# A change to a kernel

A Trainium2 kernel in raw Bass. Each change is traced through the code before it is run; then its result is given, and at the end why.

## The inputs

From the reference program:

~~~python
D_MODEL = 1024
BATCH = 1
SEQ = 256
DEPTH = 2
GRID_W = 64
CTX_LEN = 256
CHUNK = 64
GLA_HEADS = 4
GLA_DK = 64
GLA_DV = 128
GLA_GATE_RANK = 16
GLA_GATE_TAU = 16.0
ATT_Q_HEADS = 8
ATT_KV_HEADS = 2
ATT_HEAD_DIM = 64
ATT_GROUP = ATT_Q_HEADS // ATT_KV_HEADS
ROPE_AXIS_DIM = ATT_HEAD_DIM // 2
ROPE_THETA = 10000.0
Q_BLOCK = 128
HGRN_HEADS = 8
HGRN_DF = 128
HGRN_DV = D_MODEL // HGRN_HEADS
D_FF = ((8 * D_MODEL + 3 * 256 - 1) // (3 * 256)) * 256
EVEN_SIZES = (GLA_HEADS * GLA_DK, GLA_HEADS * GLA_DK, GLA_HEADS * GLA_DV, GLA_HEADS * GLA_DV, 2 * GLA_GATE_RANK,
              ATT_Q_HEADS * ATT_HEAD_DIM, ATT_KV_HEADS * ATT_HEAD_DIM, ATT_KV_HEADS * ATT_HEAD_DIM)
ODD_SIZES = (HGRN_HEADS * HGRN_DF,) * 3 + (HGRN_HEADS * HGRN_DV,) * 2
EVEN_MIX = GLA_HEADS * GLA_DV + ATT_Q_HEADS * ATT_HEAD_DIM
ODD_MIX = HGRN_HEADS * HGRN_DV
N_HEADS = 16
N_KV_HEADS = 4
HEAD_DIM = D_MODEL // N_HEADS
GROUP = N_HEADS // N_KV_HEADS
ROT_DIM = HEAD_DIM // 4
TOP_K = 2
def setup_inputs(seed=0):
    out = dict(first_inputs(seed))
    for name, value in second_inputs(seed + 1).items():
        if name != "x":
            out[name + "_2"] = value
    return out
def setup_inputs(seed=0):
    import zlib
    import numpy as np
    out = dict(_drawn_inputs(seed))
    spreads = {}
    factors = {'gla_b_gate': 4.051,
     'gla_out_norm': 10.73,
     'att_q_norm': 8.0,
     'att_k_norm': 8.0,
     'hgrn_lower_bounds': 7.287,
     'hgrn_out_norm': 14.629,
     'sinks_2': 8.0,
     'norm_post_mix': 3.277,
     'norm_pre_ffn': 2.768,
     'norm_post_ffn': 3.286}
    for name, (base, spread) in spreads.items():
        noise = np.random.default_rng([zlib.crc32(name.encode()), seed]).standard_normal(out[name].shape)
        drawn = base * np.exp(spread * noise) if base else spread * noise
        out[name] = jnp.asarray(drawn.astype(out[name].dtype))
    for name, factor in factors.items():
        out[name] = (out[name] * factor).astype(out[name].dtype)
    return out
~~~

## The kernel

This version passes the check below. Parts that the changes do not touch are left out, as marked.

~~~python
from contextlib import ExitStack
import numpy as np
import concourse.bass as bass
from concourse import mybir
F32 = mybir.dt.float32
I32 = mybir.dt.int32
U32 = mybir.dt.uint32
ALU = mybir.AluOpType
ACT = mybir.ActivationFunctionType
AX = mybir.AxisListType
P = 128
D = 1024
KD = D // P
CTX_TILES = (0, 1)
LAT_TILES = (2, 3)
ALL_TILES = CTX_TILES + LAT_TILES
START = 16
SLOTS = 3
SLOT = 7168
EPS_RMS = 1e-6
EPS_LN = 1e-5
LEVELS = (64, 32, 16, 8, 4, 2, 1)
NL = 1 + len(LEVELS)
ATT_D = 64
NEG = -1e30
C_IDENT = 0
# ... lines 27 to 30 left out
C_MISC = C_TRI + P
C_BASE = C_MISC + P
# ... lines 33 to 39 left out
def constants():
# ... lines 41 to 57 left out
    for d in range(2):
        sums = np.zeros((NL, P, P), np.float32)
        masks = np.zeros((NL, P, P), np.float32)
        sums[0] = (t <= x) if d == 0 else (t >= x)
# ... lines 62 to 90 left out
        self.handle, self.owner, self.base = handle, owner, START
    def at(self, n):
        return self.base + n
    def passed(self, n):
        self.base += n
class Chain:
    def __init__(self, handle):
        self.handle, self.n = handle, 0
# ... lines 99 to 102 left out
class Ring:
    def __init__(self, loaded, free):
        self.loaded, self.free, self.pos = loaded, free, 0
    def slot(self, j):
        return (self.pos + j) % SLOTS
    def round(self, j):
        return (self.pos + j) // SLOTS
def program(nc, a, out):
# ... lines 111 to 115 left out
    def sb(cx, name, shape, dt=F32):
        return cx.enter_context(nc.sbuf_tensor(unique(name), shape, dt))
    def pb(cx, name, shape, dt=F32):
        return cx.enter_context(nc.psum_tensor(unique(name), shape, dt))
    sem = lambda name: root.enter_context(nc.semaphore(name))
    signals = []
    def signal(name, owner):
        s = Signal(sem(name), owner)
        signals.append(s)
        return s
# ... lines 126 to 132 stand in the diff
    ring_buf = sb(root, "ring_buf", [P, SLOTS, SLOT])
    X = sb(root, "X", [P, 4, D])
    hT = sb(root, "hT", [P, KD, 4 * P])
    const = sb(root, "const", [P, C_BASE])
    scT = sb(root, "scT", [P, KD, 32])
    mod_gain = sb(root, "mod_gain", [P, 2, 2, KD, 2])
    mod_shift = sb(root, "mod_shift", [P, 2, 2, KD, 2])
    mod_lines = sb(root, "mod_lines", [P, 2, 2, 512])
    ident = const[:, C_IDENT:C_IDENT + P]
    ones = const[:, C_ONES:C_ONES + P]
    sel = lambda r, n, at=0: const[at:at + n, C_SEL + r * P:C_SEL + (r + 1) * P]
    half_power = const[:, C_MISC:C_MISC + 1]
    block = root.enter_context(nc.Block())
    link_a = lambda ins: act_chain.link(nc.scalar, ins)
# ... lines 147 to 154 stand in the diff
            for s, _ in under_way:
                eng.wait_ge(s[0], s[1])
# ... lines 157 to 172 left out
    def slot_view(j, rows, width):
        return ring_buf[:, ring.slot(j), 0:rows * width].rearrange("p (k n) -> p k n", k=rows)
    def stream(sp, j, src, turn=0):
        rows, width = src.shape[1], src.shape[2]
        sp.wait_ge(ring_free[ring.slot(j)].handle, START + ring.round(j) + turn)
        sp.dma_start(slot_view(j, rows, width), src).then_inc(ring_loaded[ring.slot(j)], 16)
    def await_item(pe, j, turn=0):
        pe.wait_ge(ring_loaded[ring.slot(j)], 16 * (ring.round(j) + 1) + 16 * turn)
    def free_item(j):
        nc.tensor.drain().then_inc(ring_free[ring.slot(j)].handle, 1)
    def by_rows(w):
        return w.rearrange("(k p) n -> p k n", p=P)
    s_norm = {n: signal(n, o) for n, o in (
        ("norm_sums", "scalar"), ("norm_rstd", "gpsimd"), ("norm_scaled", "vector"), ("norm_psum", "tensor"),
# ... lines 187 to 190 left out
        ("lin_psum", "tensor"), ("lin_taken_a", "scalar"), ("lin_taken_v", "vector"))}
    class ColumnsAhead:
        def __init__(self, bank, width, tile):
            self.bank, self.width, self.tile = bank, width, tile
        def part(self, item, ks):
            view = slot_view(item, KD, self.width)
# ... lines 197 to 200 left out
        def between(self, pe, seam, item):
            await_item(pe, item)
            seam.columns_made(pe, 0, 0)
            self.part(item, range(KD // 2))
        def early(self, pe, seam):
            seam.columns_made(pe, 0, 1, after=1)
            self.part(0, range(KD // 2, KD)).then_inc(s_lin["lin_psum"].handle, 1)
        def whole(self, pe):
            await_item(pe, 0)
            for k in ("ple_out_a", "ple_out_v"):
                pe.wait_ge(s_ple[k].handle, s_ple[k].at(-1))
            self.part(0, range(KD)).then_inc(s_lin["lin_psum"].handle, 1)
    def linear(w, tiles, take, cuts, banks, parts=KD, behind=None):
        with ExitStack() as cx:
            ps = banks
            S = s_lin
            groups = [(j, t, lo + o, min(lo + o + step, hi), o) for j, (lo, hi, step) in enumerate(cuts)
# ... lines 218 to 223 left out
            def _(pe):
                for n, (j, t, lo, hi, o) in enumerate(groups):
                    if n == 0 or groups[n - 1][0] != j:
                        await_item(pe, j)
# ... lines 228 to 231 left out
                    view = slot_view(j, parts, cuts[j][1] - cuts[j][0])
# ... lines 233 to 235 left out
                    mm.then_inc(S["lin_psum"].handle, 1)
# ... lines 237 to 239 left out
            def _(act):
                for n, (j, t, lo, hi, o) in enumerate(groups):
                    if n % 2 == 0:
                        act.wait_ge(S["lin_psum"].handle, S["lin_psum"].at(n + 1))
# ... lines 244 to 279 left out
        def attach(self, gates, turned, made, room, y_done, in_psum=True):
# ... lines 281 to 331 left out
                    nc.gpsimd.tensor_tensor(r, r, half_power, ALU.pow).then_inc(s_norm["norm_rstd"].handle, 1)
# ... lines 333 to 386 left out
        def columns_made(self, pe, i, half, after=0):
            out = s_norm["norm_out_a"] if half == 0 else s_norm["norm_out_v"]
            pe.wait_ge(out.handle, out.at(i + 1 - after * len(self.tiles)))
        def passed(self):
            n = len(self.tiles)
            s_post["post_gate"].passed(1)
            s_post["post_sums"].passed(n), s_post["post_added"].passed(2 * n), s_post["post_rstd"].passed(n)
            if self.following is not None:
                s_norm["norm_sums"].passed(2 * n), s_norm["norm_rstd"].passed(n), s_norm["norm_scaled"].passed(2 * n)
            for k in ("norm_psum", "norm_out_a", "norm_out_v"):
                s_norm[k].passed(n)
# ... lines 398 to 407 left out
    def project(w, tiles, Y, seam, pairs, of=lambda k, t: hT[:, k, t * P:(t + 1) * P], begun=None, ahead=None, early=None,
                following=None, first_made=False):
# ... lines 410 to 503 left out
    def feed_forward(w_gate, w_up, w_down, cuts, tiles, Y, seam, pairs, late=lambda dve: None,
                     beside=None, ahead=None, following=None):
        nt, wide, first_col = len(tiles), len(tiles) * P, tiles[0] * P
        nb = [(hi - lo) // P for lo, hi in cuts]
        at = [sum(nb[:j]) for j in range(len(cuts))]
# ... lines 509 to 536 left out
                def product(ps, view, i, lo=0):
                    for k in range(KD):
                        mm = nc.tensor.matmul(ps[:, lo:wide], view[:, k, i * P:(i + 1) * P],
                                              hT[:, k, first_col + lo:first_col + wide], start=k == 0, stop=k == KD - 1)
                    return mm
# ... lines 542 to 653 left out
    GH, GK, GV, RANK = 4, 64, 128, 16
    O_Q, O_K, O_V, O_G, O_Z = 0, 256, 512, 1024, 1536
    O_AQ, O_AK, O_AV, O_END = 1568, 2080, 2208, 2336
# ... lines 657 to 928 left out
    def attend(A, q_col, k_col, v_col, kv_heads, q_tiles, room_T, made, mask=None, sinks=None, scale=1.0):
# ... lines 930 to 943 left out
        with ExitStack() as cx:
# ... lines 945 to 959 left out
            def _(pe):
                def stage(r):
                    kv, kind, b = rounds[r]
                    if r > 0:
                        before = ready_of[rounds[r - 1][1]]
# ... lines 965 to 990 left out
                def turned(u):
                    pe.wait_ge(S["att_shares"].handle, S["att_shares"].at(u + 1))
                    pe.wait_ge(S["att_T_ready_a"].handle, S["att_T_ready_a"].at(u))
                    pe.wait_ge(S["att_T_ready_v"].handle, S["att_T_ready_v"].at(u))
                    for h in range(2):
                        for k in range(len(keys_of(u))):
                            mm = nc.tensor.transpose(ps_t[:, h, k, :], probs[:, u % 2, h, k * P:(k + 1) * P], ident)
                    mm.then_inc(S["att_turned"].handle, 1)
# ... lines 999 to 1020 left out
            def _(act):
# ... lines 1022 to 1027 left out
                def softmax(u):
# ... lines 1029 to 1031 left out
                    src, sign = (ps_s[u % 2], 1.0) if mask is None else (masked[:, u % 2, :, :], -1.0)
# ... lines 1033 to 1058 left out
            def _(dve):
# ... lines 1060 to 1063 left out
                def maxima(u):
# ... lines 1065 to 1067 left out
                    src = ps_s[u % 2][:, :, 0:nk]
# ... lines 1069 to 1072 left out
                    first = [3.0e38, 3.0e38]
                    if sinks is not None:
                        own = minus[:, 4 * kv + 2 * p:4 * kv + 2 * p + 2]
                        first = [own[:, h:h + 1] for h in range(2)]
# ... lines 1077 to 1115 left out
    s_qk = {n: signal(n, o) for n, o in (("qk_squares", "vector"), ("qk_rstd", "gpsimd"))}
    s_open = {n: signal(n, o) for n, o in (
# ... lines 1118 to 1124 stand in the diff
        QK_TILES = LAT_TILES + CTX_TILES
        groups = [(j, t, lo + o, min(lo + o + step, hi), o) for j, (lo, hi, step) in enumerate(cuts)
                  for t in (QK_TILES if j == 1 else ALL_TILES) for o in range(0, hi - lo, step)]
        ng, pieces = len(groups), 40
# ... lines 1129 to 1132 left out
        with ExitStack() as cx:
            cond = sb(cx, "cond", [16, P])
# ... lines 1135 to 1137 left out
            gains = sb(cx, "mod_gains", [P, 3, 512])
            line0 = sb(cx, "mod_line0", [P, 512])
# ... lines 1140 to 1146 stand in the diff
            ps_gate = pb(cx, "ps_gate", [P, 512])
            gla_w = sb(cx, "gla_w", [RANK + 1, 2, GH * GK])
# ... lines 1149 to 1151 left out
            tails = [ring_buf[:, ring.slot(3 + j), KD * 512:SLOT] for j in range(2)]
            zT = tails[0][0:RANK + 1, 0:1024].rearrange("r (t d n) -> r t d n", t=4, d=2)
            gate = tails[0][:, 1024:3072].rearrange("p (t n) -> p t n", t=4)
            mag = tails[1][:, 256:1280].rearrange("p (b n) -> p b n", b=2)
            sq = A[:, 3, 0:heads * ATT_D]
# ... lines 1157 to 1163 stand in the diff
            S, N, L = s_open, s_norm, s_lin
            piece_src = lambda m: by_rows(a["mod_w"][layer_of(1 + m // 8)])[
                :, m % 8, kind_of(1 + m // 8) * 2048:(kind_of(1 + m // 8) + 1) * 2048]
            def counters(owner):
                def _(eng):
                    for x in signals:
                        if x.owner == owner:
                            eng.sem_inc(x.handle, START)
# ... lines 1172 to 1174 left out
            def take_input(eng, n):
                j, t, lo, hi, o = groups[n]
                return copy_on(eng, A[:, t, lo:hi], ps_lin[:, n % 4, 0:hi - lo])
            def finished(n):
                before = 0 if n == 0 else done_after[n - 1]
                return [q for q in range(1, 6) if before < 8 * q <= done_after[n]]
# ... lines 1181 to 1187 stand in the diff
                    if m >= ROOMS:
                        sp.wait_ge(S["mod_used"].handle, S["mod_used"].at(m + 1 - ROOMS))
                    sp.dma_start(pieces_buf[:, m % ROOMS, :, :].rearrange("p j n -> p (j n)"), piece_src(m))\
                        .then_inc(mod_loaded[m % ROOMS], 16)
# ... lines 1192 to 1204 stand in the diff
                nc.tensor.transpose(ps_col[:, 0:16], cond[:, :], ident[0:16, 0:16]).then_inc(S["cond_psum"].handle, 1)
                pe.wait_ge(S["mod_clear"].handle, S["mod_clear"].at(2))
                def strips(ps, w, k):
                    for j in range(4):
# ... lines 1209 to 1214 stand in the diff
                    for k in range(rows):
                        mm = strips(ps_mod[0], lambda x: view[:, k, x * 512:(x + 1) * 512], k0 + k)
# ... lines 1217 to 1227 stand in the diff
                    pe.wait_ge(S["mod_cols_taken"].handle, S["mod_cols_taken"].at(q))
                    for c in range(4):
# ... lines 1230 to 1243 stand in the diff
                    else:
                        pe.wait_ge(G["z_ready"].handle, G["z_ready"].at(1))
                    for t in range(4):
                        mm = nc.tensor.transpose(ps_gate[0:RANK, t * P:(t + 1) * P],
                                                 A[:, t, O_Z + d * RANK:O_Z + (d + 1) * RANK], ident)
                    mm.then_inc(G["z_psum"].handle, 1)
# ... lines 1250 to 1283 stand in the diff
                        for q in finished(n - 1):
                            columns(q)
# ... lines 1286 to 1291 left out
                for q in finished(ng - 1):
# ... lines 1293 to 1316 stand in the diff
                        .then_inc(G["z_ready"].handle, 1)
                def log_gate(act, t):
# ... lines 1319 to 1321 left out
                    nc.scalar.activation(mag[:, t % 2, :], ps_gate[:, :], ACT.Abs).then_inc(G["logit_abs"].handle, 1)
                    act.wait_ge(G["logit_abs"].handle, G["logit_abs"].at(t + 1))
                    link_a(nc.scalar.activation(mag[:, t % 2, :], mag[:, t % 2, :], ACT.Exp, scale=-1.0))
# ... lines 1325 to 1330 stand in the diff
                    take_input(nc.scalar, n).then_inc(L["lin_taken_a"].handle, 1)
                    if n == 8:
                        act.wait_ge(L["lin_taken_a"].handle, L["lin_taken_a"].at(4))
                        act.wait_ge(L["lin_taken_v"].handle, L["lin_taken_v"].at(4))
                        for t in range(4):
                            nc.scalar.activation(A[:, t, O_G:O_Z], A[:, t, O_G:O_Z], ACT.Silu)
# ... lines 1337 to 1344 left out
            def _(pool):
                def lines(q):
# ... lines 1347 to 1350 left out
                    load(pool, "pool", *[
# ... lines 1352 to 1356 left out
                        for j in range(4) if names[j // 2] is not None])
# ... lines 1358 to 1369 stand in the diff
                     (qk_gain[:, 0, :], a["att_q_norm"][0:1, :].partition_broadcast(P)),
                     (qk_gain[:, 1, :], a["att_k_norm"][0:1, :].partition_broadcast(P)))
                pool.sem_inc(loads_ready.handle, 1)
# ... lines 1373 to 1382 left out
            def _(dve):
                nc.vector.memset(bias[:, :, :], 0.0)
                link_v(nc.vector.memset(gains[:, :, :], 1.0))
                nc.vector.sem_inc(S["mod_clear"].handle, 1)
                link_v(nc.vector.memset(scT[:, :, :], 0.0))
                dve.wait_ge(S["cond_psum"].handle, S["cond_psum"].at(1))
                link_v(nc.vector.tensor_copy(scT[:, :, 0:2], ps_col[:, 0:16].rearrange("p (w k) -> p k w", w=2)))
                nc.vector.sem_inc(S["mod_clear"].handle, 1)
                def scaled(i):
                    if i >= 2:
                        dve.wait_ge(N["norm_psum"].handle, N["norm_psum"].at(i - 1))
                    nc.vector.tensor_scalar(xn[:, i % 2, :], X[:, ALL_TILES[i], :], rstd[:, i:i + 1], None, ALU.mult)\
                        .then_inc(N["norm_scaled"].handle, 1)
                def rows(q):
                    if q == 0:
# ... lines 1398 to 1404 stand in the diff
                    nc.vector.sem_inc(S["mod_rows"].handle, 1)
                def take_columns(q):
                    layer, kind = layer_of(q), kind_of(q)
                    dve.wait_ge(S["mod_cols"].handle, S["mod_cols"].at(q + 1))
                    for dst, site, j in (((mod_shift, 0, 0), (mod_gain, 0, 2)), ((mod_shift, 1, 2),),
                                         ((mod_gain, 1, 0),))[kind]:
# ... lines 1411 to 1432 stand in the diff
                        .then_inc(G["logit_low"].handle, 1)
# ... lines 1434 to 1438 left out
                def squares(i):
                    t = QK_TILES[i]
                    dve.wait_ge(L["lin_taken_a"].handle, L["lin_taken_a"].at(5 + i))
                    dve.wait_ge(L["lin_taken_v"].handle, L["lin_taken_v"].at(5 + i))
# ... lines 1443 to 1446 left out
                def normed(i):
# ... lines 1448 to 1456 left out
                    if t in LAT_TILES:
# ... lines 1458 to 1460 left out
                        sin = grid[:, 1, t - 2, :].unsqueeze(1).to_broadcast([P, heads, 32])
# ... lines 1462 to 1467 left out
                for n in range(ng):
# ... lines 1469 to 1474 stand in the diff
                        rows(q)
# ... lines 1476 to 1482 stand in the diff
                        low_gate(0)
# ... lines 1484 to 1501 left out
                    take_columns(q)
# ... lines 1503 to 1514 stand in the diff
        attended = lambda b, t: A[:, t, O_AQ + b * P:O_AQ + (b + 1) * P]
        @block.gpsimd
        def _(pool):
            load(pool, "pool", *T.loads())
            made = ring_buf[:, ring.slot(3), KD * 512 + 1024:KD * 512 + 3072].rearrange("p (t n) -> p t n", t=4)
            for t in range(4):
                link_g(nc.gpsimd.tensor_copy(g[:, t, :, :].rearrange("p d n -> p (d n)"), made[:, t, :]))
            load(pool, "pool", (T.gain, a["gla_out_norm"][0:1, :].partition_broadcast(P)))
            save_gate_rows(pool)
        attend(A, O_AQ, O_AK, O_AV, 2, [(0, (0, 1)), (1, (0, 1)), (2, (0, 1, 2, 3)), (3, (0, 1, 2, 3))],
               lambda cx, nkt: hT[:, 4:8, :].rearrange("p k n -> p (k n)")
               .rearrange("p (b h t n) -> p b h t n", b=2, h=2, t=nkt), attended)
        bank = pb(bank_at, "ps_main", [P, 8, 512])
        pairs = bank_pairs(bank, 4, 6, 0, 2)
# ... lines 1529 to 1535 stand in the diff
            for m, (i, h) in enumerate(order):
# ... lines 1537 to 1543 stand in the diff
    HH = 8
    odd_others = [sem(f"odd_others{j}") for j in range(SLOTS)]
# ... lines 1546 to 1552 left out
    class LowerBounds:
# ... lines 1554 to 1560 left out
        def pool_steps(self, pool):
            load(pool, "pool", (self.lb[:, :], a["hgrn_lower_bounds"][:, 0, :]),
                 (self.lb1[:, :], a["hgrn_lower_bounds"][:, 1, :]))
            pool.sem_inc(loads_ready.handle, 1)
# ... lines 1565 to 1568 left out
            pool.sem_inc(loads_ready.handle, 1)
        def sp_steps(self, sp, h, landed):
            if h == 0:
                sp.wait_ge(loads_ready.handle, loads_ready.at(0))
# ... lines 1573 to 1580 left out
        def dve_steps(self, dve):
            b0, b1, top, inv = self.lb[:, :], self.lb1[:, :], self.top[:, :], self.inv[:, :]
            dve.wait_ge(loads_ready.handle, loads_ready.at(1))
# ... lines 1584 to 1592 left out
            nc.vector.sem_inc(s_odd["bound_ready"].handle, 1)
        def passed(self):
            s_odd["bound_ready"].passed(2), s_odd["bound_exp"].passed(1), loads_ready.passed(2)
    class ForgetsAhead(Following):
        def __init__(self, bank):
            self.bank = bank
        def forget(self, item, t):
            view = slot_view(item, KD, 256)
# ... lines 1601 to 1604 left out
        def between(self, pe, seam, item):
            seam.columns_made(pe, 0, 0)
            seam.columns_made(pe, 0, 1)
            await_item(pe, item)
# ... lines 1609 to 1614 left out
    def odd_mixer(O, bounds, bank):
        w = by_rows(a["odd_w_in"][0])
        col = lambda which, h: w[:, :, bass.ds(h * P + which * D, P)]
        Q, FF, FB, I, OG = range(5)
# ... lines 1619 to 1624 left out
        with ExitStack() as cx:
# ... lines 1626 to 1638 left out
            pairs = {x: flat[x].rearrange("p (b c) -> p b c", c=4) for x in flat}
# ... lines 1640 to 1649 left out
            ks = sb(cx, "hg_k_buf", [P, 2, 4, 256])
# ... lines 1651 to 1657 left out
            rstd = sb(cx, "hg_rstd", [P, 2, 2])
            gain = sb(cx, "hg_gain", [P, P])
            junk = sb(cx, "hg_junk", [P, P])
# ... lines 1661 to 1683 left out
            def _(sp):
                for h in range(HH):
                    for j, parts in enumerate(((FF, FB), (I, OG, Q))):
# ... lines 1687 to 1689 left out
                        view = slot_view(2 * h + j, KD, len(parts) * P)
# ... lines 1691 to 1696 left out
            def _(pool):
# ... lines 1698 to 1702 left out
                def keys(h, d):
# ... lines 1704 to 1706 left out
                    before = kT[:, h % 2, 2 * d:2 * d + 2, :].rearrange("p t n -> p (t n)")
# ... lines 1708 to 1842 left out
                def product(k):
                    pe.wait_ge(s_tr["turn_taken"].handle, s_tr["turn_taken"].at(k // 2 + 1))
                    if k == 0:
                        pe.wait_ge(Z["hg_taken"].handle, Z["hg_taken"].at(len(steps)))
                    for h in range(2):
                        if k == 0:
                            await_item(pe, 2 * HH + h)
                        for i, t in enumerate(LAT_TILES):
                            nc.tensor.matmul(ps_product(i, h), hT[:, k, t * P:(t + 1) * P],
                                             slot_view(2 * HH + h, KD, 512)[:, k, :], start=k == 0, stop=False)
# ... lines 1853 to 2119 left out
    EXPERTS = 8
# ... lines 2121 to 2184 left out
        def passed(self):
            GatedSeam.passed(self)
            for x in s_rot.values():
                x.passed(1)
            loads_ready.passed(2)
# ... lines 2190 to 2214 left out
        def attach(self, gates, turned, made, room, y_done, in_psum=True):
# ... lines 2216 to 2300 left out
        def columns_made(self, pe, i, half, after=0):
# ... lines 2302 to 2312 left out
        def passed(self):
            for k in ("norm_scaled", "norm_psum"):
                s_norm[k].passed(len(self.tiles))
            s_norm["norm_out_a"].passed(3 if self.first_on_act else 2)
            s_norm["norm_out_v"].passed(1 if self.first_on_act else 2)
            s_post["ln_var"].passed(len(self.tiles)), s_post["post_rstd"].passed(len(self.tiles))
            loads_ready.passed(1)
# ... lines 2320 to 2325 left out
    class LayerInputAhead(Following):
        def __init__(self, pair, layer, kept):
            self.pair, self.layer, self.kept = pair, layer, kept
        def part(self, item, ks):
            view = slot_view(item, KD, 512)
# ... lines 2331 to 2346 left out
    def per_layer_input(layer, kept, late, pairs, following):
        tiles, S = LAT_TILES, s_ple
        with ExitStack() as cx:
            G = sb(cx, "ple_gate_buf", [P, 2, D])
            inT = sb(cx, "ple_inT", [P, 2, 2, P])
            ps_gate, ps_proj = ([x.rearrange("p h n -> p (h n)") for x in pairs[n:n + 2]] for n in (0, 2))
            turned = [x.rearrange("p (k n) -> p k n", n=P) for x in ps_gate]
# ... lines 2354 to 2360 left out
            def _(pe):
                for h in range(2):
                    cols = slice(h * 512, (h + 1) * 512)
                    await_item(pe, h)
                    for i, t in enumerate(tiles):
                        view = slot_view(h, KD, 512)
# ... lines 2367 to 2376 left out
                        view = slot_view(2, 2, D)
# ... lines 2378 to 2464 left out
    moe_fetched = sem("moe_fetched")
    moe_rows = nc.dram_tensor("moe_rows", (13 * 96, D), F32, kind="Internal").ap()
    moe_tokens = nc.dram_tensor("moe_tokens", (1 + 2 * P, D), F32, kind="Internal").ap()
# ... lines 2468 to 2474 stand in the diff
    PARTS = 3
    PIECES = [(0, 1024), (1024, 1024), (2048, 1024), (3072, 512)]
# ... lines 2477 to 2495 left out
    def router_product(router, bank):
        def early(pe):
            for i in range(2):
                pe.wait_ge(s_norm["norm_out_a"].handle, s_norm["norm_out_a"].at(i - 1))
                if i == 1:
                    pe.wait_ge(s_norm["norm_out_v"].handle, s_norm["norm_out_v"].at(0))
# ... lines 2502 to 2506 left out
    def projection_ahead(layer):
        def ahead(sp):
            j = -1
            sp.wait_ge(ring_free[ring.slot(j)].handle, START + ring.round(j) + 1)
            sp.dma_start(projection_weights(), by_rows(a["w_ple_proj_2"][layer])).then_inc(proj_loaded, 16)
# ... lines 2512 to 2514 left out
    def experts(Y, kept, layer, seam, ps_g):
        S = s_moe
        with ExitStack() as cx:
# ... lines 2518 to 2530 left out
            slot = sb(cx, "moe_slot", [P, 2, 2, EXPERTS])
# ... lines 2532 to 2538 left out
            table = sb(cx, "moe_table_buf", [1, 2, 16], I32)
# ... lines 2540 to 2568 left out
            L, N = s_ple, s_norm
# ... lines 2570 to 2575 left out
            ps_gate = [ps_y, ps_t[:, :, :].rearrange("p k n -> p (k n)")]
# ... lines 2577 to 2812 left out
                def turned(p, n0, c):
                    pe.wait_ge(S["moe_hidden"].handle, S["moe_hidden"].at(c + 1) + n0)
                    pe.wait_ge(S["moe_hidden_T"].handle, S["moe_hidden_T"].at(c) + n0)
                    if c == NP - 1:
                        pe.wait_ge(S["moe_xg"].handle, S["moe_xg"].at(2) + p)
                    for i in range(PIECES[c][1] // 2 // P):
                        mm = nc.tensor.transpose(ps_t[:, i, :], hid[:, i * P:(i + 1) * P], ident)
                    mm.then_inc(S["moe_turned"].handle, 1)
# ... lines 2821 to 3076 left out
    def rest(bank, bank_at):
        with ExitStack() as cx:
            kept = Kept(cx)
            Y = sb(cx, "Y2", [P, 4, D])
# ... lines 3081 to 3117 left out
        A = sb(cx, "even_A", [P, 4, O_END])
# ... lines 3119 to 3128 left out
    with ExitStack() as cb:
        bounds = LowerBounds(cb)
        with ExitStack() as cx:
            Y = sb(cx, "Y", [P, 4, D])
# ... lines 3133 to 3159 left out
~~~

## The check

Each version is built for the chip and then run in the instruction-level simulator with its race detector on. The run must end, and the outputs must be finite and agree with the reference within bounds. A version can fail by a data race, a semaphore race, a deadlock, NaN or inf, wrong values, a read of memory that it has not written, or a refusal by the build. The simulator fills memory that was never written with NaN and refuses most reads of bytes that still belong to an earlier tile.

## Change 1, to the kernel above

~~~diff
--- before.py
+++ after.py
@@ -126,7 +126,7 @@
     ring_loaded = [sem(f"ring_loaded{s}") for s in range(SLOTS)]
     ring_free = [signal(f"ring_free{s}", "tensor") for s in range(SLOTS)]
     ring = Ring(ring_loaded, ring_free)
-    loads = {q: [[sem(f"loads_{q}{k}"), 0] for k in range(5)] for q in ("act", "pool")}
+    loads = {q: [[sem(f"loads_{q}{k}"), 0] for k in range(n)] for q, n in (("act", 4), ("pool", 5))}
     act_chain, dve_chain, pool_chain = Chain(sem("act_chain")), Chain(sem("dve_chain")), Chain(sem("pool_chain"))
     loads_ready = signal("loads_ready", "gpsimd")
     met = {e: [sem(f"met_{e}"), 0] for e in ("tensor", "scalar", "vector", "gpsimd")}
@@ -147,8 +147,9 @@
     link_v = lambda ins: dve_chain.link(nc.vector, ins)
     link_g = lambda ins: pool_chain.link(nc.gpsimd, ins)
     def load(eng, queue, *pairs):
-        for n in range(0, len(pairs), 5):
-            under_way = list(zip(loads[queue], pairs[n:n + 5]))
+        rooms = len(loads[queue])
+        for n in range(0, len(pairs), rooms):
+            under_way = list(zip(loads[queue], pairs[n:n + rooms]))
             for s, (dst, src) in under_way:
                 s[1] += 16
                 eng.dma_start(dst, src).then_inc(s[0], 16)
@@ -1118,7 +1119,8 @@
         ("cond_silu", "scalar"), ("cond_psum", "tensor"), ("mod_clear", "vector"), ("mod_used", "tensor"),
         ("mod_psum", "tensor"), ("mod_rows", "vector"), ("mod_cols", "tensor"), ("mod_cols_taken", "vector"))}
     ROOMS = 3
-    tokens_loaded = sem("tokens_loaded")
+    tokens_loaded, latents_loaded, half_loaded = sem("tokens_loaded"), sem("latents_loaded"), sem("half_loaded")
+    table_loaded = loads["act"][3]
     mod_loaded = [sem(f"mod_loaded{j}") for j in range(ROOMS)]
     def opening(A):
         cuts = [(896, 1792, 448), (1792, O_END, 272), (0, 896, 448)]
@@ -1140,7 +1142,7 @@
             xn = A[:, 3, 0:2 * D].rearrange("p (b n) -> p b n", b=2)
             sums = sb(cx, "open_sums", [P, 4])
             rstd = sb(cx, "open_rstd", [P, 4])
-            junk = hT[:, 0:2, :].rearrange("p k n -> p (k n)")
+            junk = A[:, 2, 0:D]
             ps_mod = [pb(cx, f"ps_mod{i}", [P, 512]) for i in range(2)]
             ps_col = pb(cx, "ps_col", [P, 512])
             ps_lin = pb(cx, "ps_lin", [P, 4, 512])
@@ -1157,7 +1159,9 @@
             parts = tails[1][:, 1280:1280 + 4 * heads * 32].rearrange("p (j h e) -> p j h e", j=4, e=32)
             G, Q = s_gate, s_qk
             columns_of = ps_col[:, 0:32].rearrange("p (c j w) -> p c j w", c=4, j=4)
-            turned = lambda i: ps_lin[:, i % 2 * 2:i % 2 * 2 + 2, :].rearrange("p b (k n) -> p (b k) n", n=P)
+            turned_half = lambda i, half: (ps_lin[:, 2 * i + half, :] if i < 2 else (ps_gate, ps_mod[0])[half][:, :])\
+                .rearrange("p (k n) -> p k n", n=P)
+            HALF = KD // 2
             strip_rows = const[:, C_MISC + 40:C_MISC + 48]
             one_of = lambda q: const[:, C_MISC + 50 + kind_of(q):C_MISC + 51 + kind_of(q)]
             line = lambda q: line0[:, :] if kind_of(q) == 0 else mod_lines[:, layer_of(q), kind_of(q) - 1, :]
@@ -1181,7 +1185,6 @@
             @block.sync
             def _(sp):
                 sp.dma_start(X[:, 0:2, :], a["ctx"].rearrange("o (t p) d -> p (o t) d", p=P)).then_inc(tokens_loaded, 16)
-                sp.dma_start(X[:, 2:4, :], a["x"].rearrange("o (t p) d -> p (o t) d", p=P)).then_inc(tokens_loaded, 16)
                 for j, (k, rows) in enumerate(first_rows):
                     stream(sp, j, by_rows(a["mod_w"][0])[:, k:k + rows, 0:2048])
                 def piece(m):
@@ -1192,13 +1195,25 @@
                 def weights(j):
                     lo, hi, _ = cuts[j]
                     stream(sp, 3 + j, by_rows(a["even_w_in"][0])[:, :, lo:hi])
-                weights(0)
+                def quarter(x):
+                    lo, hi, _ = cuts[2]
+                    rows = slice(2 * x, 2 * x + 2)
+                    if x == 0:
+                        sp.wait_ge(ring_free[ring.slot(5)].handle, START + ring.round(5))
+                    sp.dma_start(slot_view(5, KD, hi - lo)[:, rows, :], by_rows(a["even_w_in"][0])[:, rows, lo:hi])\
+                        .then_inc(half_loaded if x < 3 else ring_loaded[ring.slot(5)], 16)
+                first = by_rows(a["even_w_in"][0])[:, :, cuts[0][0]:cuts[0][1]]
+                stored = slot_view(3, KD, cuts[0][1] - cuts[0][0])
+                sp.wait_ge(ring_free[ring.slot(3)].handle, START + ring.round(3))
+                sp.dma_start(stored[:, 0:HALF, :], first[:, 0:HALF, :]).then_inc(ring_loaded[ring.slot(3)], 16)
+                sp.dma_start(stored[:, HALF:KD, :], first[:, HALF:KD, :]).then_inc(half_loaded, 16)
+                sp.dma_start(X[:, 2:4, :], a["x"].rearrange("o (t p) d -> p (o t) d", p=P)).then_inc(latents_loaded, 16)
                 for m in range(pieces):
                     piece(m)
                     if m == 5:
                         weights(1)
-                    if m == 13:
-                        weights(2)
+                    if m in (13, 16, 19, 22):
+                        quarter((m - 13) // 3)
             @block.tensor
             def _(pe):
                 pe.wait_ge(S["cond_silu"].handle, S["cond_silu"].at(1))
@@ -1209,6 +1224,15 @@
                         mm = nc.tensor.matmul(ps[32 * j:32 * j + 32, :], scT[:, k, :], w(j), start=k == 0,
                                               stop=k == KD - 1, tile_position=(0, 32 * j))
                     return mm
+                def turn_tile(i):
+                    pe.wait_ge(N["norm_scaled"].handle, N["norm_scaled"].at(i + 1))
+                    if i == 3:
+                        pe.wait_ge(N["norm_out_v"].handle, N["norm_out_v"].at(3))
+                        pe.wait_ge(N["norm_out_a"].handle, N["norm_out_a"].at(3))
+                    for k in range(KD):
+                        mm = nc.tensor.transpose(turned_half(i, k // HALF)[:, k % HALF, :], xn[:, i % 2, k * P:(k + 1) * P],
+                                                 ident)
+                    mm.then_inc(N["norm_psum"].handle, 1)
                 for j, (k0, rows) in enumerate(first_rows):
                     await_item(pe, j)
                     view = slot_view(j, rows, 2048)
@@ -1217,11 +1241,16 @@
                     if j == 2:
                         mm.then_inc(S["mod_psum"].handle, 1)
                     free_item(j)
+                    if j == 1:
+                        turn_tile(0)
+                        turn_tile(1)
                 def piece(m):
                     q, k = 1 + m // 8, m % 8
                     pe.wait_ge(mod_loaded[m % ROOMS], 16 * (m // ROOMS + 1))
                     if k == 0 and q >= 2:
                         pe.wait_ge(S["mod_rows"].handle, S["mod_rows"].at(q - 1))
+                    if k == 0 and q == 2:
+                        pe.wait_ge(N["norm_out_v"].handle, N["norm_out_v"].at(4))
                     strips(ps_mod[q % 2], lambda x: pieces_buf[:, m % ROOMS, x, :], k).then_inc(S["mod_used"].handle, 1)
                 def columns(q):
                     pe.wait_ge(S["mod_rows"].handle, S["mod_rows"].at(q + 1))
@@ -1230,14 +1259,6 @@
                         mm = nc.tensor.matmul(ps_col[:, 8 * c:8 * c + 8], line(q)[:, c * P:(c + 1) * P], strip_rows,
                                               start=True, stop=True)
                     mm.then_inc(S["mod_cols"].handle, 1)
-                def turn_tile(i):
-                    pe.wait_ge(N["norm_scaled"].handle, N["norm_scaled"].at(i + 1))
-                    if i >= 2:
-                        pe.wait_ge(N["norm_out_v"].handle, N["norm_out_v"].at(i - 1))
-                        pe.wait_ge(N["norm_out_a"].handle, N["norm_out_a"].at(i - 1))
-                    for k in range(KD):
-                        mm = nc.tensor.transpose(turned(i)[:, k, :], xn[:, i % 2, k * P:(k + 1) * P], ident)
-                    mm.then_inc(N["norm_psum"].handle, 1)
                 def turn_low_rank(d):
                     if d == 0:
                         pe.wait_ge(L["lin_taken_v"].handle, L["lin_taken_v"].at(5))
@@ -1250,34 +1271,42 @@
                 def logits(t):
                     if t == 0:
                         pe.wait_ge(G["z_ready"].handle, G["z_ready"].at(2))
-                        pe.wait_ge(loads_ready.handle, loads_ready.at(3))
+                        pe.wait_ge(loads_ready.handle, loads_ready.at(2))
                     else:
                         pe.wait_ge(G["logit_abs"].handle, G["logit_abs"].at(t))
                     for d in range(2):
                         mm = nc.tensor.matmul(ps_gate[:, d * 256:(d + 1) * 256], zT[:, t, d, :], gla_w[:, d, :],
                                               start=True, stop=True)
                     mm.then_inc(G["logit_psum"].handle, 1)
-                turn_tile(0)
-                turn_tile(1)
                 columns(0)
-                turn_tile(2)
-                turn_tile(3)
+                def product(n, ks):
+                    j, t, lo, hi, o = groups[n]
+                    view = slot_view(3 + j, KD, cuts[j][1] - cuts[j][0])
+                    for k in ks:
+                        mm = nc.tensor.matmul(ps_lin[:, n % 4, 0:hi - lo], hT[:, k, t * P:(t + 1) * P],
+                                              view[:, k, o:o + hi - lo], start=k == 0, stop=k == KD - 1)
+                    return mm
+                await_item(pe, 3)
+                pe.wait_ge(S["cond_silu"].handle, S["cond_silu"].at(2))
+                product(0, range(1))
+                pe.wait_ge(N["norm_out_a"].handle, N["norm_out_a"].at(1))
+                product(0, range(1, HALF))
+                pe.wait_ge(N["norm_out_v"].handle, N["norm_out_v"].at(1))
+                product(1, range(HALF))
+                pe.wait_ge(half_loaded, 16)
                 for n, (j, t, lo, hi, o) in enumerate(groups):
-                    if n == 0 or groups[n - 1][0] != j:
+                    if n > 0 and groups[n - 1][0] != j:
                         await_item(pe, 3 + j)
+                        if j == 2:
+                            pe.wait_ge(half_loaded, 4 * 16)
                     if j == 0:
-                        pe.wait_ge(N["norm_out_v"].handle, N["norm_out_v"].at(max(t + 1, 3)))
-                        pe.wait_ge(N["norm_out_a"].handle, N["norm_out_a"].at(max(t + 1, 3)))
-                    if n == 2:
-                        pe.wait_ge(N["norm_out_v"].handle, N["norm_out_v"].at(4))
-                        pe.wait_ge(N["norm_out_a"].handle, N["norm_out_a"].at(4))
+                        pe.wait_ge(N["norm_out_v"].handle, N["norm_out_v"].at(t + 1))
+                        pe.wait_ge(N["norm_out_a"].handle, N["norm_out_a"].at(t + 1))
                     reader = L["lin_taken_a"] if n % 2 == 0 else L["lin_taken_v"]
                     pe.wait_ge(reader.handle, reader.at(n // 2 - 1))
-                    view = slot_view(3 + j, KD, cuts[j][1] - cuts[j][0])
-                    for k in range(KD):
-                        mm = nc.tensor.matmul(ps_lin[:, n % 4, 0:hi - lo], hT[:, k, t * P:(t + 1) * P],
-                                              view[:, k, o:o + hi - lo], start=k == 0, stop=k == KD - 1)
-                    mm.then_inc(L["lin_psum"].handle, 1)
+                    product(n, range(HALF if n < 2 else 0, KD)).then_inc(L["lin_psum"].handle, 1)
+                    if n in (1, 2):
+                        turn_tile(n + 1)
                     if n + 1 == ng or groups[n + 1][0] != j:
                         free_item(3 + j)
                     if n > 0:
@@ -1293,24 +1322,39 @@
                     columns(q)
             @block.scalar
             def _(act):
-                load(act, "act", (ident, a["table"][:, C_IDENT:C_IDENT + P]),
-                     (cond[0:8, :], a["c"].rearrange("o (k p) -> (o k) p", p=P)),
-                     (cond[8:16, :], a["c_ctx"].rearrange("(k p) -> k p", p=P)))
+                first = ((cond[0:8, :], a["c"].rearrange("o (k p) -> (o k) p", p=P)),
+                         (cond[8:16, :], a["c_ctx"].rearrange("(k p) -> k p", p=P)),
+                         (ident, a["table"][:, C_IDENT:C_IDENT + P]),
+                         (const[:, P:C_BASE], a["table"][:, P:C_BASE]))
+                for s, (dst, src) in zip(loads["act"], first):
+                    s[1] += 16
+                    act.dma_start(dst, src).then_inc(s[0], 16)
+                for s in loads["act"][0:3]:
+                    act.wait_ge(s[0], 16)
                 nc.scalar.activation(cond[:, :], cond[:, :], ACT.Silu).then_inc(S["cond_silu"].handle, 1)
-                act.wait_ge(tokens_loaded, 32)
-                for i, t in enumerate(ALL_TILES):
-                    nc.scalar.activation(junk, X[:, t, :], ACT.Square, accum_out=sums[:, i:i + 1])\
+                def sum_squares(i):
+                    nc.scalar.activation(junk, X[:, ALL_TILES[i], :], ACT.Square, accum_out=sums[:, i:i + 1])\
                         .then_inc(N["norm_sums"].handle, 1)
                     act.wait_ge(N["norm_sums"].handle, N["norm_sums"].at(i + 1))
-                act.wait_ge(S["mod_cols_taken"].handle, S["mod_cols_taken"].at(1))
-                for i, t in enumerate(ALL_TILES):
+                def modulated(act, i):
                     act.wait_ge(N["norm_psum"].handle, N["norm_psum"].at(i + 1))
-                    w = 0 if t in LAT_TILES else 1
-                    for k in range(KD // 2):
-                        last = nc.scalar.activation(hT[:, k, t * P:(t + 1) * P], turned(i)[:, k, :], ACT.Identity,
+                    t, w = ALL_TILES[i], 0 if ALL_TILES[i] in LAT_TILES else 1
+                    for k in range(HALF):
+                        last = nc.scalar.activation(hT[:, k, t * P:(t + 1) * P], turned_half(i, 0)[:, k, :], ACT.Identity,
                                                     bias=mod_shift[:, 0, 0, k, w:w + 1],
                                                     scale=mod_gain[:, 0, 0, k, w:w + 1])
+                        if i == 0 and k == 0:
+                            last.then_inc(S["cond_silu"].handle, 1)
                     last.then_inc(N["norm_out_a"].handle, 1)
+                act.wait_ge(tokens_loaded, 16)
+                sum_squares(0)
+                sum_squares(1)
+                act.wait_ge(S["mod_cols_taken"].handle, S["mod_cols_taken"].at(1))
+                modulated(act, 0)
+                modulated(act, 1)
+                act.wait_ge(latents_loaded, 16)
+                sum_squares(2)
+                sum_squares(3)
                 def low_rank(act, d):
                     act.wait_ge(G["z_psum"].handle, G["z_psum"].at(d + 1))
                     nc.scalar.activation(zT[0:RANK, :, d, :], ps_gate[0:RANK, :].rearrange("r (t n) -> r t n", t=4), ACT.Copy)\
@@ -1325,6 +1369,10 @@
                     nc.scalar.activation(mag[:, t % 2, :], mag[:, t % 2, :], ACT.Ln, bias=1.0)\
                         .then_inc(G["logit_log"].handle, 1)
                 for n in range(0, ng, 2):
+                    if n == 2:
+                        modulated(act, 2)
+                    if n == 4:
+                        modulated(act, 3)
                     act.wait_ge(L["lin_psum"].handle, L["lin_psum"].at(n + 1))
                     if n == 22:
                         act.wait_ge(Q["qk_squares"].handle, Q["qk_squares"].at(4))
@@ -1358,12 +1406,13 @@
                     pool.sem_inc(loads_ready.handle, 1)
                 pool.wait_ge(S["mod_clear"].handle, S["mod_clear"].at(1))
                 lines(0)
-                load(pool, "pool", (const[:, P:C_BASE], a["table"][:, P:C_BASE]))
-                pool.sem_inc(loads_ready.handle, 1)
-                pool.wait_ge(N["norm_sums"].handle, N["norm_sums"].at(4))
-                link_g(nc.gpsimd.tensor_scalar(rstd[:, :], sums[:, :], 1.0 / D, EPS_RMS, ALU.mult, ALU.add))
-                nc.gpsimd.tensor_tensor(rstd[:, :], rstd[:, :], half_power.to_broadcast([P, 4]), ALU.pow)\
-                    .then_inc(N["norm_rstd"].handle, 1)
+                pool.wait_ge(table_loaded[0], 16)
+                for lo in (0, 2):
+                    pool.wait_ge(N["norm_sums"].handle, N["norm_sums"].at(lo + 2))
+                    r = rstd[:, lo:lo + 2]
+                    link_g(nc.gpsimd.tensor_scalar(r, sums[:, lo:lo + 2], 1.0 / D, EPS_RMS, ALU.mult, ALU.add))
+                    nc.gpsimd.tensor_tensor(r, r, half_power.to_broadcast([P, 2]), ALU.pow)\
+                        .then_inc(N["norm_rstd"].handle, 1)
                 load(pool, "pool", (gla_w[0:RANK, :, :], a["gla_w_gate"][0].rearrange("d r n -> r d n")),
                      (gla_w[RANK:RANK + 1, :, :], a["gla_b_gate"][0:1]),
                      (grid[:, :, :, :].rearrange("p f t n -> p (f t n)"), a["table"][:, C_GRID:C_CAUSAL]),
@@ -1398,7 +1447,7 @@
                         dve.wait_ge(S["mod_psum"].handle, S["mod_psum"].at(1))
                     else:
                         dve.wait_ge(S["mod_used"].handle, S["mod_used"].at(8 * q))
-                    dve.wait_ge(loads_ready.handle, loads_ready.at(q + 2 if q == 0 else q + 3))
+                    dve.wait_ge(loads_ready.handle, loads_ready.at(q + 1 if q == 0 else q + 2))
                     link_v(nc.vector.scalar_tensor_tensor(out=line(q), in0=ps_mod[q % 2][:, :], scalar=one_of(q),
                                                           in1=bias[:, q % 2, :], op0=ALU.add, op1=ALU.add))
                     link_v(nc.vector.tensor_tensor(line(q), line(q), gains[:, kind_of(q), :], ALU.mult))
@@ -1411,22 +1460,26 @@
                         last = nc.vector.tensor_copy(dst[:, layer, site, :, :].rearrange("p (j c) w -> p j c w", j=2),
                                                      columns_of[:, :, j:j + 2, :].rearrange("p c j w -> p j c w"))
                     last.then_inc(S["mod_cols_taken"].handle, 1)
+                def modulated(dve, i):
+                    dve.wait_ge(N["norm_psum"].handle, N["norm_psum"].at(i + 1))
+                    t, w = ALL_TILES[i], 0 if ALL_TILES[i] in LAT_TILES else 1
+                    for k in range(HALF, KD):
+                        last = nc.vector.tensor_scalar(hT[:, k, t * P:(t + 1) * P], turned_half(i, 1)[:, k - HALF, :],
+                                                       mod_gain[:, 0, 0, k, w:w + 1],
+                                                       mod_shift[:, 0, 0, k, w:w + 1], ALU.mult, ALU.add)
+                    last.then_inc(N["norm_out_v"].handle, 1)
                 dve.wait_ge(N["norm_rstd"].handle, N["norm_rstd"].at(1))
                 scaled(0)
                 scaled(1)
+                dve.wait_ge(table_loaded[0], 16)
                 rows(0)
                 take_columns(0)
                 dve.wait_ge(S["mod_cols_taken"].handle, S["mod_cols_taken"].at(1))
-                for i, t in enumerate(ALL_TILES):
-                    if i + 2 < 4:
-                        scaled(i + 2)
-                    dve.wait_ge(N["norm_psum"].handle, N["norm_psum"].at(i + 1))
-                    w = 0 if t in LAT_TILES else 1
-                    for k in range(KD // 2, KD):
-                        last = nc.vector.tensor_scalar(hT[:, k, t * P:(t + 1) * P], turned(i)[:, k, :],
-                                                       mod_gain[:, 0, 0, k, w:w + 1],
-                                                       mod_shift[:, 0, 0, k, w:w + 1], ALU.mult, ALU.add)
-                    last.then_inc(N["norm_out_v"].handle, 1)
+                modulated(dve, 0)
+                modulated(dve, 1)
+                dve.wait_ge(N["norm_rstd"].handle, N["norm_rstd"].at(2))
+                scaled(2)
+                scaled(3)
                 def low_gate(t):
                     dve.wait_ge(G["logit_psum"].handle, G["logit_psum"].at(t + 1))
                     nc.vector.tensor_scalar(gate[:, t, :], ps_gate[:, :], 0.0, None, ALU.min)\
@@ -1469,6 +1522,8 @@
                     if n % 2 == 1:
                         dve.wait_ge(L["lin_psum"].handle, L["lin_psum"].at(n + 1))
                         take_input(nc.vector, n).then_inc(L["lin_taken_v"].handle, 1)
+                    if n in (1, 3):
+                        modulated(dve, 2 + n // 2)
                     for q in finished(n - 1) if n > 0 else []:
                         take_columns(q)
                     for q in finished(n):
@@ -1476,7 +1531,7 @@
                     if n == 7:
                         link_v(nc.vector.memset(zT, 1.0))
                     if n == 9:
-                        dve.wait_ge(loads_ready.handle, loads_ready.at(3))
+                        dve.wait_ge(loads_ready.handle, loads_ready.at(2))
                         link_v(nc.vector.tensor_scalar(qk_gain[:, 0, :], qk_gain[:, 0, :], ATT_D ** -0.5, None, ALU.mult))
                         squares(0)
                     if n == 11:
@@ -1503,12 +1558,12 @@
             ring.pos += 6
             for n in ("norm_sums", "norm_scaled", "norm_psum", "norm_out_v", "norm_out_a"):
                 N[n].passed(4)
-            N["norm_rstd"].passed(1), loads_ready.passed(8)
+            N["norm_rstd"].passed(2), loads_ready.passed(7)
             G["z_psum"].passed(2), G["z_ready"].passed(2)
             for n in ("logit_psum", "logit_low", "logit_abs", "logit_log", "gates_made"):
                 G[n].passed(4)
             Q["qk_squares"].passed(4), Q["qk_rstd"].passed(4)
-            S["cond_silu"].passed(1), S["cond_psum"].passed(1), S["mod_clear"].passed(2)
+            S["cond_silu"].passed(2), S["cond_psum"].passed(1), S["mod_clear"].passed(2)
             L["lin_psum"].passed(ng), L["lin_taken_a"].passed(ng // 2), L["lin_taken_v"].passed(ng // 2)
             meet()
     def first_layer_even(A, g, T, bank_at, following):
@@ -1529,7 +1584,7 @@
         gla_pairs(A, g, T, bank, following(pairs))
         return bank, pairs
     def finish(tiles, order):
-        done = sem("out_written")
+        done, before = half_loaded, 4 * 16
         @block.sync
         def _(sp):
             n = 2 * len(tiles)
@@ -1537,7 +1592,7 @@
                 sp.wait_ge(s_ple["ple_added"].handle, s_ple["ple_added"].at(m + 1 - n))
                 sp.dma_start(out[0, i * P:(i + 1) * P, h * 512:(h + 1) * 512], X[:, tiles[i], h * 512:(h + 1) * 512])\
                     .then_inc(done, 16)
-            sp.wait_ge(done, 16 * n)
+            sp.wait_ge(done, before + 16 * n)
             for e in met:
                 sp.wait_ge(met[e][0], met[e][1])
         root.close()
@@ -2468,7 +2523,7 @@
     s_moe["moe_number"], s_moe["moe_number_taken"] = s_open["cond_psum"], s_open["mod_clear"]
     s_moe["moe_number_seen"] = s_open["cond_silu"]
     moe_loaded = [sem(f"moe_loaded{s}") for s in range(3)]
-    moe_second_loaded, SECOND_BEFORE = tokens_loaded, 32
+    moe_second_loaded, SECOND_BEFORE = tokens_loaded, 16
     moe_free = [signal(f"moe_free{s}", "tensor") for s in range(3)]
     WIDE, NARROW = 64, 32
     ROOM = WIDE + NARROW
~~~

### Trace

1. The hunks, in order.
   - `loads`: four "act" semaphores instead of five; `load` batches by `rooms`.
   - New `latents_loaded` and `half_loaded`; `table_loaded = loads["act"][3]`.
   - `junk` moves from hT to `A[:, 2, 0:D]`.
   - `turned_half` replaces `turned`: ps_lin banks 0 to 3 for tiles 0 and 1, ps_gate and ps_mod[0] for tiles 2 and 3.
   - SP: latents load later; the first weight item is two DMAs and the third is four quarters.
   - PE: `turn_tile` moves up; `piece` gains a wait; logits wait for `loads_ready.at(2)`; `product` splits groups 0 and 1 in k.
   - ACT: four initial DMAs, `sum_squares`, `modulated`, and an extra `cond_silu` increment.
   - Pool: the table load goes; rstd is made in two halves.
   - DVE: `loads_ready` indices drop by one; `modulated` is split; a table wait is added.
   - `passed` counts change; `finish` reuses `half_loaded`; `SECOND_BEFORE` becomes 16.

2. `loads` and the table. `first` has four pairs for four semaphores, and ACT waits 16 on the first three: both halves of cond, and ident. PE starts after `cond_silu.at(1)`, so ident and cond have landed. Who guards `const[:, P:C_BASE]`? Pool waits `table_loaded[0]` at 16 before `half_power`, and DVE waits it before `rows(0)`, which reads `one_of(q)`. PE reads `strip_rows` only in `columns`, after `mod_rows`, which DVE raises after its table wait. Closed.

3. `loads_ready`. Pool now raises it once for lines(0), once for the gla_w and grid batch, then for lines(1) to lines(5): 7. `rows(0)` waits at(1); `rows(1)` waits at(3), the third increment; `rows(5)` waits at(7). Logits and `qk_gain` wait at(2). `passed(7)` agrees.

4. `half_loaded`. The second half of item 3 adds 16, and quarters 0, 1, 2 add 48, giving 64; quarter 3 goes to ring_loaded of slot(5). Can quarter 0 satisfy PE's `pe.wait_ge(half_loaded, 16)` early? Quarter 0 follows `piece(13)` on SP, which first waits `mod_used.at(11)`, raised by PE's piece(10). The `piece` calls lie in the part of PE's loop whose lines are partly left out, but `piece` on PE is called after that wait in the printed order of definitions and loop. Before j = 2 PE waits `await_item(pe, 5)` and 64, the full sum. `finish` waits 64 + 16n, again the full sum. The semaphore is consistent.

5. `tokens_loaded` now counts 16, for ctx alone, and ACT waits 16 before `sum_squares(0)`. DVE reads X tiles 0 and 1 after rstd, hence after ACT's wait. The latents are guarded by `latents_loaded` at 16 before `sum_squares(2)`, and DVE's scaled(2) waits `norm_rstd.at(2)`. `SECOND_BEFORE` = 16 matches.

6. `junk` in `A[:, 2, 0:1024]` against xn in `A[:, 3, 0:2048]`: different rows. Group 4 writes `A[:, 2, 896:1344]` from ACT, after ACT's own `norm_sums` waits. Group 5 on DVE writes 1344:1792, outside junk. xn is last read by turn_tile(3), issued after group 2; group 6, the first to write A row 3, follows it on PE, and its copy waits `lin_psum.at(7)`. Closed.

7. Groups: j = 0 has width 896 and step 448, so n = 0, 1 are tile 0; 2, 3 tile 1; 4, 5 tile 2; 6, 7 tile 3. Then n = 8 to 15 and 16 to 23, ng = 24. Is there a cycle around the tiles? After group 1 PE does turn_tile(2), needing scaled(2). DVE issues that after modulated(1), with rstd from ACT's sum_squares(2) and (3), which follow ACT's modulated(1). None of these needs group 1. turn_tile(3), after group 2, needs `norm_out` at 3: ACT runs modulated(2) at the top of its n = 2 trip, needing only norm_psum 3, and DVE runs it after its n = 1 copy. Group 4 then waits for 3, group 6 for 4. No cycle.

8. Banks of tiles 2 and 3: ps_mod[0] was read by rows(0) before DVE's modulated(0), and norm_scaled for tile 2 follows that. Reuse by pieces of q = 2 waits `norm_out_v.at(4)`. ps_gate is next used by `turn_low_rank`, which waits for lin_taken_v 5, that is n = 9, after modulated(3) on DVE; ACT's modulated(3) precedes its n = 4 copy and is behind PE's group 6 wait. Closed.

9. Banks of tiles 0 and 1. `turned_half(0, 0)` is `ps_lin[:, 0, :]`, viewed as four 128-column blocks k = 0 to 3. Group 0 writes `ps_lin[:, n % 4, 0:hi - lo]`, that is bank 0, columns 0:448, on all 128 partitions. What holds its first matmul back from ACT's reads of bank 0?

10. The lines on PE are `pe.wait_ge(S["cond_silu"].handle, S["cond_silu"].at(2))`, `product(0, range(1))`, then the wait for `norm_out_a.at(1)`, then `product(0, range(1, HALF))`. On ACT, `modulated(act, 0)` runs k = 0 to 3, each reading `turned_half(0, 0)[:, k, :]`. The second cond_silu increment is on `if i == 0 and k == 0`, so it marks completion of the k = 0 read alone. ACT then still has to read columns 128:256, 256:384 and 384:512 of bank 0.

11. The matmul at k = 0 has start=True and writes columns 0:448, covering k = 1 and k = 2 wholly and 64 columns of k = 3. Its operand `hT[:, 0, 0:128]` is ready, so the signal is sound for SBUF. It is not sound for PSUM. Does another wait order them? `columns(0)` precedes ACT's modulated(0) through mod_cols_taken, so it gives nothing. `await_item(pe, 3)` concerns a weight DMA only. `norm_out_a.at(1)`, which follows ACT's k = 3, comes after the matmul. Nothing orders the two.

12. The other early products: `product(1, range(HALF))` writes bank 1, behind `norm_out_v.at(1)`, after DVE's last read of it. Groups 2 and 3 wait both norm_outs at 2 for banks 2 and 3. Only group 0's first matmul is exposed. The Trainium skill's PSUM page also says that TensorE and ScalarE must not access one bank and quadrant together, whatever the columns; here even the columns overlap.

13. Ranking. Semaphore counts, the split loads and the tile schedule close on the printed lines. The bank 0 overlap exists on every schedule as a missing order: ACT's reads for k = 1 to 3 of tile 0 against PE's write by `product(0, range(1))`. It comes before any output could be compared, so the race detector should report it first; wrong values would only follow from it. The forecast is a data race on ps_lin bank 0.

Verdict before the run: it fails with a data race (chance of passing: 4 in 100).

### Result

The version failed with a data race.

~~~text
PsumBankConflict: PSUM bank conflict (core 0): PE WRITE(ps_lin) and the earlier Activation READ(ps_lin) both use PSUM bank 3, partitions 0-31, and nothing orders them: the earlier instruction is Activation instruction #11 and engine PE is only synchronized with Activation instructions through #8.
Prior Instruction I-887 : ACT Activation out=[dt.float32@hT_set+1536:[[4096, 128], [1, 128]]] in=[dt.float32@ps_lin_set+384:[[2048, 128], [1, 128]], dt.float32@mod_shift_set+7:[[64, 128], [1, 1]], dt.float32@mod_gain_set+7:[[64, 128], [1, 1]], 0] func=ActivationFunctionType.Identity  update:S[norm_out_a]++1
Current Instruction I-348 :  PE Matmult wait:S[cond_silu]>=18 out=[dt.float32@ps_lin_set:[[2048, 128], [1, 448]]] in=[dt.float32@ring_buf_set:[[21504, 128], [1, 448]], dt.float32@hT_set:[[4096, 128], [1, 128]]] start_tensor_calc=True stop_tensor_calc=False tile_size=(128, 128) tile_position=(0, 0) 
~~~

## Trying a fix

Steps 9 to 11 found it: PE's Matmult I-348, behind cond_silu>=18, meets Activation's read I-887 in physical PSUM bank 3, ps_lin's first. A repair must separate the banks; ps_gate is idle then, so tile 0 can use it and the early product stays.

~~~diff
--- before.py
+++ after.py
@@ -1160,5 +1160,5 @@
             G, Q = s_gate, s_qk
             columns_of = ps_col[:, 0:32].rearrange("p (c j w) -> p c j w", c=4, j=4)
-            turned_half = lambda i, half: (ps_lin[:, 2 * i + half, :] if i < 2 else (ps_gate, ps_mod[0])[half][:, :])\
+            turned_half = lambda i, half: (ps_lin[:, 2 * i + half, :] if 0 < 2 * i + half < 4 else (ps_gate, ps_mod[0])[half][:, :])\
                 .rearrange("p (k n) -> p k n", n=P)
             HALF = KD // 2
~~~

Group 0 then owns ps_lin bank 0 from its first matmul, while ACT reads tile 0 from ps_gate. The new risk is reuse of ps_gate by `turn_tile(2)`, but PE has by then passed `norm_out_a.at(1)`. No count or allocation changes. The race stopped the run early, so a hidden fault in left-out loop lines, such as the placing of `piece`, remains the main doubt. Chance of passing: 81 in 100.

The patched version passed the check.

The run confirms that the unordered pair on ps_lin's first bank is gone and that no check fails behind it; the patched version was not run on a chip. The patch cures the fault and gives up neither the early product nor an overlap. "A repair must separate the banks" is false: holding `product(0, range(1))` behind `norm_out_a.at(1)` would also order the pair, at the cost of the early start. Only tile 0's first half moves to `ps_gate`.

## Why change 1 failed

The rule comes from the message and the Trainium skill's PSUM page: two engines may not use one bank and quadrant with nothing ordering them. The kernel before the change held group 0 behind both norm_outs at `max(t + 1, 3)`, which is 3, so the reads of tiles 0 and 2 in that bank had ended. A chip is exposed too: by that page an overlap raises `PSUM_COLLISION` and spoils the read, and the matmul can overwrite unread tile 0 data.

The trace in hindsight. Steps 9 to 11 decided it, and they hold. The result settles the question of step 11: no other wait orders the pair. Step 12's "Only group 0's first matmul is exposed" agrees with the waits on the rest of group 0's first half and on group 1's. Step 4 leaned on left-out lines for where PE calls `piece`; the passing run raises no objection to the `half_loaded` counts, which the patched version leaves alone. The trace named no second fault, and the run of the patched version showed none.

To carry over. When a consumer is released by a signal on the first of several reads, check that its output does not share a bank and quadrant with the remaining reads, or that another wait orders it after them; readiness of its SBUF operand does not free the PSUM bank.
